# A change to a kernel

A Trainium2 kernel in raw Bass. Each change is traced through the code before it is run; then its result is given, and at the end why.

## The inputs

From the reference program:

~~~python
D_MODEL = 1024
BATCH = 1
SEQ = 256
DEPTH = 1
DEC_BATCH = 1
DEC_SEQ = 64
PAST_LEN = 512
CHUNK = 64
N_META = 16
Q_BLOCK = 128
M_HEADS = 4
M_DK = D_MODEL // M_HEADS
M_DV = D_MODEL // M_HEADS
M_QK = M_HEADS * M_DK
M_V = M_HEADS * M_DV
CONV_W = 4
A_HEADS = 8
NOPE_DIM = 128
ROPE_DIM = 64
V_HEAD = 128
Q_LORA = 3 * D_MODEL // 8
KV_LORA = D_MODEL // 4
ROPE_THETA = 10000.0
ATTN_SCALE = (NOPE_DIM + ROPE_DIM) ** -0.5
N_EXPERTS = 32
TOP_K = 4
D_FF = D_MODEL
SWIGLU_LIMIT = 7.0
SWIGLU_ALPHA = 1.702
MOE_BLOCK = 128
EPS = 1e-6
IN_SIZES = (2 * M_QK, M_V, M_V, M_HEADS, M_HEADS, Q_LORA, KV_LORA, ROPE_DIM, D_MODEL, D_MODEL)
IN_SPLITS = tuple(int(s) for s in np.cumsum(IN_SIZES)[:-1])
D_IN = int(sum(IN_SIZES))
kernel_name = 'hybrid_mlstm_mla_moe_stream_step'
~~~

The reference program's inputs, by name, type and shape:

~~~text
x_prompt: float32 [1, 256, 1024]
x_sample: float32 [1, 64, 1024]
cache_kv_latent: float32 [1, 1, 512, 256]
cache_k_rope: float32 [1, 1, 512, 64]
state_mlstm_C: float32 [1, 1, 4, 256, 256]
state_mlstm_n: float32 [1, 1, 4, 256]
state_mlstm_m: float32 [1, 1, 4]
state_conv: float32 [1, 1, 3, 2048]
meta_tokens: float32 [16, 1024]
g_mix_norm: float32 [1, 1024]
w_in: float32 [1, 1024, 6856]
b_if: float32 [1, 8]
w_conv: float32 [1, 4, 2048]
b_conv: float32 [1, 2048]
g_mh_norm: float32 [1, 1024]
w_proj_a: float32 [1, 1024, 1024]
g_q_norm: float32 [1, 384]
g_kv_norm: float32 [1, 256]
w_uq: float32 [1, 384, 1536]
w_uk: float32 [1, 256, 8, 128]
w_uv: float32 [1, 256, 8, 128]
w_proj_b: float32 [1, 1024, 1024]
w_out: float32 [1, 1024, 1024]
g_ffn_norm: float32 [1, 1024]
w_router: float32 [1, 1024, 32]
b_router: float32 [1, 32]
w_gate_up: float32 [1, 32, 1024, 2048]
b_gate_up: float32 [1, 32, 2048]
w_down: float32 [1, 32, 1024, 1024]
b_down: float32 [1, 32, 1024]
g_final_norm: float32 [1024]
~~~

## The kernel

This version passes the check below. Parts that the changes do not touch are left out, as marked.

~~~python
import concourse.bass as bass
import numpy as np
from concourse import mybir
from contextlib import ExitStack
F32 = mybir.dt.float32
I32 = mybir.dt.int32
U32 = mybir.dt.uint32
ALU = mybir.AluOpType
ACT = mybir.ActivationFunctionType
AX = mybir.AxisListType
D = 1024
KD = D // 128
TS, TM, TX = 64, 16, 256
TP = TM + TX
NT = TS + TP
PAST = 512
ROWS = [(0, 128), (128, 128), (256, NT - 256)]
CHUNKS = [(0, 64), (64, 16)] + [(80 + 64 * c, 64) for c in range(4)]
KEYS = [(64, 128), (192, 128), (320, 16), (0, 64)]
MH, AH = 4, 8
NOPE, ROPE, KVL, QL = 128, 64, 256, 384
NE, TOPK, BLK = 32, 4, 64
MAXB = NE + NT * TOPK // BLK
NB1 = MAXB + 2
# ... lines 25 to 30 left out
for _name, _n in [("ident", 128), ("ones", 128), ("below", 128), ("cos", NT), ("sin", NT), ("swap", 128),
                  ("mask", NT), ("expert", NE), ("block", NB1), ("lane", 1),
                  ("slot", BLK), ("thr", 6), ("pad", 3), ("tok4", 12)]:
# ... lines 34 to 38 left out
VEC_AT = {name: sum(n for _, n in VEC[:j]) for j, (name, _) in enumerate(VEC)}
VEC_N = sum(n for _, n in VEC)
def constants():
# ... lines 42 to 48 left out
    half = ROPE // 2
    pos = np.concatenate([TM + PAST + np.arange(TS), np.arange(TP)]).astype(np.float32)
    freq = np.float32(10000.0) ** (-np.arange(half, dtype=np.float32) / np.float32(half))
# ... lines 52 to 54 left out
    put("swap", np.kron(np.eye(2), np.roll(np.eye(ROPE), half, axis=0)))
# ... lines 56 to 59 left out
    put("expert", np.tile(np.arange(NE), (128, 1)))
    put("block", np.tile(np.arange(NB1), (128, 1)))
    p = np.arange(128)[:, None]
    put("lane", p % 32)
    put("slot", np.tile(np.arange(BLK), (128, 1)))
    put("thr", np.tile(np.array([-1] + [BLK * n for n in range(1, 6)]), (128, 1)))
    first = np.repeat([c0 for c0, _ in ROWS], TOPK)[None, :]
    put("tok4", TOPK * (first + p - NT))
    put("pad", np.concatenate([TOPK * NT + p % BLK, 2 * (TOPK * NT + p % BLK) + p // BLK,
                               np.where(p % BLK, 2 * NT, NT - 1)], axis=1))
    return c
PANELS = [("low", 0), ("kv", 1), ("uq0", 2), ("ukuv", 3), ("qk0", 0), ("qk1", 1), ("qk2", 0), ("uq1", 2), ("qk3", 1),
# ... lines 72 to 78 stand in the diff
            (pair[:, 2 * (TS + TM):2 * NT].rearrange("p (c h t) -> p c h t", c=4, h=2)[:, :, h, :],
             src[:, TS + TM:NT].rearrange("p (c t) -> p c t", c=4))]
FILL_AT = {"q": 0, "ql": 1, 0: 2, 5: 3, 6: 4, 7: 5}
FILL_MLA = [("qk", n) for n in range(1, 16)] + [("v", n) for n in range(8)]
def mla_fill(hp, at):
    if hp == 3:
        at = {6: None, 7: 6}.get(at, at)
    n = 6 * hp + FILL_AT[at] if at in FILL_AT else len(FILL_MLA)
# ... lines 87 to 97 left out
def job_list():
# ... lines 99 to 139 left out
    j += [("out", 0, 0), ("out", 0, 1), ("out", 1, 0), ("x1T", 0, 0), ("x1T", 0, 1), ("out", 1, 1), ("lg", 0)]
    j += [("out", 2, 0), ("x1T", 1, 0), ("x1T", 1, 1), ("out", 2, 1), ("x1T", 2, 0), ("lg", 1), ("x1T", 2, 1)]
    j += [("pos",), ("cntT",), ("lg", 2), ("pend",), ("tab",), ("be",)]
    return j
JOBS = job_list()
JOB = {name: n for n, name in enumerate(JOBS)}
assert len(JOB) == len(JOBS)
def qcol(col):
    return col if col < TS else col + 3
def build(nc, i, o, x_rows_dram, y_rows_dram):
    with ExitStack() as ctx:
        def sb(name, shape, dt=F32):
# ... lines 152 to 170 stand in the diff
        mst = sb("mst", [4, 16])
        wprev = sb("wprev", [128, 4, 6])
        colT = sb("colT", [128, 6, 3, 4])
# ... lines 174 to 199 stand in the diff
        kvrow = r3(r_kv[:, 2016:3296], 4)
        rq = r_kv[:, 3296:3632]
        rk = r_kv[:, 3632:3968]
        sq = r3(r_v[:, 0:5 * NT], 5)
        kr_raw = r_v[0:64, 5 * NT:6 * NT]
        kr_tmp = r_v[0:64, 6 * NT:7 * NT]
        eps_x = r_v[:, 6 * NT:7 * NT]
        r_x = r_v[:, 7 * NT:8 * NT]
        rows4 = r3(r_o[0:4, :], 8)
        R_IG, R_LF, R_B, R_A, R_DN, R_WK = (rows4[:, n, :] for n in range(6))
        R_MX, R_WI = wrow[:, 0, :], wrow[:, 1, :]
        krow = r3(scratch[:, 0:1024], 2)
        vrow = r3(scratch[:, 2048:3076], 2)
        def wib(h):
            return u_pad[:, h, 0:NT] if h < 2 else wib_hi[:, h - 2, :]
        sT = r3(scratch[:, 6792:6920], 2)
        junk = scratch[:, 7048:7304]
        wexp = r3(scratch[:, 7304:7432], 2)
        C = r3(r_c[:, 0:2056], 8)
        num = r_c[:, 2056:3084].rearrange("p (b h e) -> p b h e", b=2, h=2)
        qn = r3(scratch[:, 0:672], 2)
        qlat = r3(scratch[:, 672:2016], 2)
        qr = scratch[0:64, 2016:2688]
        qx = scratch[:, 2688:3024]
        olat = scratch[:, 3360:4704].rearrange("p (r h t) -> p r h t", r=2, h=2)
        prob = [scratch[:, 4704:5280], scratch[:, 5280:5856], r_c[:, 2816:3392]]
        pT = [r3(x, 5) for x in (scratch[:, 5856:6496], scratch[:, 6496:7136], r_c[:, 3392:4032])]
        qtmp = scratch[:, 7648:7984]
        cache_row = r3(r_c[:, 0:1024], 4)
        cache_lat = r3(r_c[:, 1280:2304], 2)
        cache_kr = r_c[0:64, 2304:2816]
        ovT = r3(r_o[:, :], KD)
        mixed = r3(r_kv[:, 0:KD * NT], KD)
# ... lines 233 to 241 stand in the diff
            tab_at[0] += n
            assert tab_at[0] <= 16 * (NT + 3)
            return r_qk[0:rows, a:a + n]
# ... lines 245 to 248 left out
        onehot = small(12 * NE).rearrange("p (t k e) -> p t k e", t=3, k=4)
        chosen = r3(small(3 * NE), 3)
        gate = r3(small(24), 3)
# ... lines 252 to 255 left out
        cmpT = small(NB1, NE)
        idxf = r3(small(2 * NB1), 2)
        idx = r3(small(2 * NB1), 2)
        now = small(2)
        val4 = small(12)
# ... lines 261 to 263 left out
        gmat = r3(small(3 * NE), 3)
# ... lines 265 to 267 left out
        start = small(NE)
        be = small(NB1)
        bei = small(NB1)
# ... lines 271 to 300 stand in the diff
        b_i, b_f, m_first = (vec[0:4, VEC_AT[n]:VEC_AT[n] + 1] for n in ("b_i", "b_f", "state_mlstm_m"))
        banks = [ctx.enter_context(nc.psum_tensor(f"bank{b}", [128, 512], F32)) for b in range(8)]
        bank_full = [sem(f"bank_full{b}") for b in range(8)]
        bank_free = [sem(f"bank_free{b}") for b in range(8)]
        def bank(name):
            return banks[JOB[name] % 8]
        def filled(eng, *name):
            n = JOB[name]
            eng.wait_ge(bank_full[n % 8], n // 8 + 1)
        def taken(eng, *name):
            n = JOB[name]
            eng.wait_ge(bank_free[n % 8], n // 8 + 1)
        ld_const, ld_vec, ld_mem, ld_late, ld_ident, ld_bgu = map(sem, (
            "ld_const", "ld_vec", "ld_mem", "ld_late", "ld_ident", "ld_bgu"))
# ... lines 315 to 320 stand in the diff
        dn_in = [sem(f"dn_in{n}") for n in range(4)]
        (cq_ready, kv_ready, kr_ready, low_v, low_s, conv_done, sig_ready, qk_ready,
         tail_done, pad_set, ones_set, n_set, lg_d, lg_a, gates_x, gates4, wprev_ready, e_ready, q_scaled, hs_v, hs_s,
         hn_ready, q_ready, pmax, pnorm, mix_a, x1_ss, x1_v, x1_s, x2_ready, chosen_set, gate_x, gate_e, moe_tab,
         stored, stored_c) = map(sem, (
# ... lines 326 to 328 left out
             "x1_ss", "x1_v", "x1_s", "x2_ready", "chosen_set", "gate_x", "gate_e", "moe_tab", "stored", "stored_c"))
        m_glu, gates_set, kr_in = sem("m_glu"), sem("gates_set"), sem("kr_in")
        root_set, num_clear = sem("root_set"), sem("num_clear")
        gates_out, mx_in, emat_set, wi_in = sem("gates_out"), sem("mx_in"), sem("emat_set"), sem("wi_in")
        w_rt_set, gT_full, gT_taken = map(sem, ("w_rt_set", "gT_full", "gT_taken"))
        (m_xrow, m_gath, m_xg, m_gt, m_sig, m_hid, m_yrow, m_gate, m_up, m_down, m_store, m_dve, m_pick, m_turn, m_hidT,
         fin_v, fin_ss, fin_s, fin_out, all_out) = map(sem, (
             "m_xrow", "m_gath", "m_xg", "m_gt", "m_sig", "m_hid", "m_yrow", "m_gate", "m_up", "m_down", "m_store",
             "m_dve", "m_pick", "m_turn", "m_hidT", "fin_v", "fin_ss", "fin_s", "fin_out", "all_out"))
        m_rows_in, m_read = sem("m_rows_in"), sem("m_read")
        x_sent, yrow_free = sem("x_sent"), sem("yrow_free")
        nblkT_set, cmpT_set, gates_norm, tab_d, idx_set, table_clear, be_set, idx_now = map(sem, (
            "nblkT_set", "cmpT_set", "gates_norm", "tab_d", "idx_set", "table_clear", "be_set",
            "idx_now"))
        bd_full, bd_free, pool_goes = sem("bd_full"), sem("bd_free"), sem("pool_goes")
        fin_y = [sem(f"fin_y{n}") for n in range(12)]
# ... lines 345 to 351 stand in the diff
        in_at = {"kv": (4488, 256)}
        for n in range(4):
            in_at[f"qk{n}"] = (512 * n, 512)
# ... lines 355 to 360 left out
        for name, p in PANELS:
            if name == "low":
                w_q = pslot(p, 2048).rearrange("p (n k c) -> p n k c", n=2, k=KD)
                loads[name] = []
            elif name in in_at:
                at, n = in_at[name]
                PV[name] = r3(pslot(p, 8 * n), 8)
                loads[name] = [(PV[name], w_in[:, :, at:at + n])]
# ... lines 369 to 382 left out
            slot_sum[p] += 16 * len(loads[name])
            need[name] = slot_sum[p]
        def panel_here(eng, name):
# ... lines 386 to 391 stand in the diff
            for n in range(4):
                ks = slice(2 * n, 2 * n + 2)
                sp.dma_start(first[:, ks, :], i["first"][:, ks, :]).then_inc(ld_first[n], 16)
            def panel(name):
                slot = dict(PANELS)[name]
                for dst, src in loads[name]:
                    sp.dma_start(dst, src).then_inc(slot_in[slot], 16)
# ... lines 399 to 407 left out
            sp.dma_start(b_router_b[:, :], i["b_router"].broadcast_to([128, NE])).then_inc(ld_mem, 16)
# ... lines 409 to 449 left out
            sp.dma_start(x1[64:80, 0, :], i["meta_tokens"]).then_inc(ld_x1, 16)
            sp.dma_start(x1[80:128, 0, :], i["x_prompt"][0, 0:48, :]).then_inc(ld_x1, 16)
            sp.dma_start(x1[:, 1, :], i["x_prompt"][0, 48:176, :]).then_inc(ld_x1, 16)
# ... lines 453 to 460 stand in the diff
            panel("wo0")
# ... lines 462 to 487 stand in the diff
            sp.wait_ge(m_up, 8 * nb)
            for r in range(4):
                if r < 3:
                    sp.wait_ge(m_store, 16 * done[r] + 16)
                else:
                    sp.wait_ge(m_store, 16 * nb)
                for t, (c0, m) in enumerate(ROWS):
# ... lines 495 to 506 left out
        @block.tensor
        def _(pe):
# ... lines 509 to 515 left out
            def group(out, pairs, **kw):
                for n, (l, r) in enumerate(pairs):
                    ins = pe.matmul(out, l, r, start=(n == 0), stop=(n == len(pairs) - 1), **kw)
                return ins
            def turn(out, src):
                return pe.transpose(out, src, ident[0:src.shape[0], 0:src.shape[0]])
            def warm(b, n):
                for _ in range(n):
                    pe.matmul(b[:, 0:128], ident, ident, start=True, stop=True, skip_group_check=True)
            def project(name, panel, at, m, src=xT, kk=KD):
                b = begin(*name)
                end(group(b[0:m, 0:NT], [(PV[panel][:, k, at:at + m], src[:, k, :]) for k in range(kk)]), *name)
            low = [begin("igfr"), begin("cq", 0)]
            pe.wait_ge(root_set, 1)
            for _ in range(9):
                pe.matmul(low[0][:, 0:128], set_ones, set_ones, start=True, stop=True, skip_group_check=True)
            for k in range(KD):
# ... lines 533 to 537 left out
                for n in range(2):
                    ins = pe.matmul(low[n][:, 0:NT], w_first[:, k, 128 * n:128 * n + 128], xg_mix[:, k, :],
                                    start=(k == 0), stop=(k == KD - 1), skip_group_check=True)
# ... lines 541 to 563 left out
            def fill(name):
                if name is None:
                    return
                kind, n = name
# ... lines 568 to 571 left out
            pe.wait_ge(xt_ready, KD)
# ... lines 573 to 581 left out
            def gates_columns():
                pe.wait_ge(gates4, 1)
                b = begin("cols")
                for c, (c0, m) in enumerate(CHUNKS):
                    for q, row in enumerate((R_A, R_DN, R_WK)):
                        at = 12 * c + 4 * q
                        ins = turn(b[0:m, at:at + 4], row[:, c0:c0 + m])
                end(ins, "cols")
            def values_out(hp):
                for c in range(6):
                    taken(pe, "ol", hp, c)
                for h in (0, 1):
                    b = begin("ov", hp, h)
                    at = 128 * (2 * hp + h)
                    end(group(b[:, 0:NT], [(PV["uv"][:, r, at:at + 128], olat[:, r, h, :]) for r in (0, 1)]),
                        "ov", hp, h)
            def keys_back(c):
                c0, m = CHUNKS[c]
                q0 = qcol(c0)
# ... lines 601 to 605 left out
            def values_back(c):
                c0, m = CHUNKS[c]
                q0 = qcol(c0)
# ... lines 609 to 614 left out
                for p in range(2):
                    for j in range(2):
                        for g in range(2):
                            h = p + 2 * g
                            ins = pe.matmul(b[at_heads(g, m), 64 * p:64 * p + m], qk[:, 8 + 2 * h + j, q0:q0 + m],
                                            qk[:, 2 * h + j, q0:q0 + m], start=(j == 0), stop=(j == 1),
                                            skip_group_check=True)
                end(ins, "s", c)
            panel_here(pe, "ukuv")
            for hp in range(4):
                w = f"uq{hp // 2}"
                panel_here(pe, w)
                for h in (0, 1):
                    at = 192 * (2 * (hp % 2) + h)
                    project(("qn", hp, h), w, at, 128, cq, 3)
                b = begin("qr", hp)
                for k in range(3):
                    for h in (0, 1):
                        at = 192 * (2 * (hp % 2) + h) + 128
# ... lines 634 to 658 left out
                def scores(hp, c):
# ... lines 660 to 662 left out
                    parts = [(cache_lat, 0, PAST, cache_kr), (lat, 0, TS, krT)] if c == 0 else \
# ... lines 664 to 714 left out
            def heads_turned(c):
# ... lines 716 to 718 left out
                for k in range(4):
                    src = num[:, c % 2, k // 2, 128 * (k % 2):128 * (k % 2) + 128]
# ... lines 721 to 727 left out
            for c, (c0, m) in enumerate(CHUNKS):
                q0 = qcol(c0)
# ... lines 730 to 821 left out
            def count(t):
                n = ROWS[t][1]
                pe.wait_ge(chosen_set, t + 1)
                pe.matmul(pos[:, NE * t:NE * t + NE], cst("below")[0:n, :], chosen[0:n, t, :], start=(t == 0), stop=True,
                          skip_group_check=True)
                ins = pe.matmul(pos[:, NE * (t + 1):4 * NE].rearrange("p (a e) -> p a e", e=NE), cst("ones")[0:n, :],
                                chosen[0:n, t:t + 1, :].broadcast_to([n, 3 - t, NE]), start=(t == 0), stop=(t == 2),
                                skip_group_check=True)
                if t == 2:
                    end(ins, "pos")
                ins = pe.matmul(cntT[0:NE, 0:1], chosen[0:n, t, :], cst("ones")[0:n, 0:1], start=(t == 0), stop=(t == 2))
# ... lines 833 to 840 left out
            end(group(b[0:NE, 0:1], [(cst("below")[0:NE, 0:NE], nblkT[:, :])]), "pend")
            keep_going(begin("tab"), 5)
            pe.wait_ge(tab_d, 1)
            pairs = [(inslot[0:m, 4 * t + k, :], spread[0:m, 4 * t + k, :]) for t, (_, m) in enumerate(ROWS)
                     for k in range(4)]
            b = begin("tab")
            for n, (l, r) in enumerate(pairs):
                for half_ in range(2):
                    ins = pe.matmul(b[BLK * half_:BLK * half_ + BLK, 0:NB1], l, r, start=(n == 0), stop=(n == len(pairs) - 1),
                                    skip_group_check=True)
# ... lines 851 to 853 left out
            end(group(b[:, 0:NB1], [(cst("ones")[0:NE, :], cmpT[:, :])]), "be")
            def down_bias(b, t, s):
                c0, m = ROWS[t]
                return pe.matmul(b[0:m, :], gateT[:, c0:c0 + m], bd_rows[:, 512 * s:512 * s + 512], start=True, stop=True)
            xt_bank, ht_bank, gate_bank, up_bank, out_bank = (banks[n] for n in range(5))
            def tokens_turned():
                for k in range(8):
                    ins = turn(xt_bank[:, BLK * k:BLK * k + BLK], xrow[:, 128 * k:128 * k + 128])
# ... lines 862 to 867 left out
            def half(bank, t):
                return bank[BLK * t:BLK * t + BLK, :]
            def bias(b):
                pe.wait_ge(m_pick, b + 1)
                for q in range(4):
# ... lines 873 to 892 stand in the diff
                    for s in range(2):
# ... lines 894 to 907 stand in the diff
                pe.wait_ge(gates_set, 1)
                for t, (c0, m) in enumerate(ROWS):
                    ins = turn(xt_bank[0:NE, c0:c0 + m], gmat[0:m, t, :])
# ... lines 911 to 913 left out
            nb = pe.value_load(nbi[0:1, 0:1].bitcast(I32), min_val=NE, max_val=MAXB)
# ... lines 915 to 918 left out
            for k in range(8):
# ... lines 920 to 923 left out
                    for n in range(4):
                        down_bias(banks[4 + n], n // 2, n % 2).then_inc(bd_full, 1)
                if k == 5:
# ... lines 927 to 938 stand in the diff
                pe.wait_ge(m_read, b + 1)
# ... lines 940 to 955 stand in the diff
            hidden_turned(last)
# ... lines 957 to 963 stand in the diff
            def step(ins):
                steps[0] += 1
                ins.then_inc(act_step, 1)
                act.wait_ge(act_step, steps[0])
# ... lines 968 to 971 left out
            def signal(ins, s, v):
                ins.then_inc(s, 1)
                act.wait_ge(s, v)
            def copy(out, src, scale=1.0):
                return act.activation(out, src, ACT.Copy, scale=scale)
# ... lines 977 to 1006 left out
            for n, r in enumerate((rk, rq)):
                signal(act.activation(r, r, ACT.Sqrt), low_s, n + 1)
            def sigmoid_qk(n):
# ... lines 1010 to 1012 left out
                signal(act.activation(sig[:, n % 2, :], qk[:, n, :], ACT.Sigmoid), sig_ready, n + 1)
            act.wait_ge(pad_set, 1)
            def fill(name):
                if name is None:
                    return
                kind, n = name
# ... lines 1019 to 1055 left out
            for hp in range(4):
# ... lines 1057 to 1069 left out
                for c in range(8):
                    if c < 6:
# ... lines 1072 to 1075 left out
                        parts = [(0, PAST), (PAST, TS)] if c == 0 else [(0, CHUNKS[c][0] + m - TS)]
# ... lines 1077 to 1194 left out
            nb = act.value_load(nbi[0:1, 0:1].bitcast(I32), min_val=NE, max_val=MAXB)
# ... lines 1196 to 1201 left out
            with act.Fori(0, nb) as b:
                act.wait_ge(m_gt, b + 1)
                act.activation(sg, gt, ACT.Sigmoid, scale=ALPHA).then_inc(m_sig, 1)
# ... lines 1205 to 1207 left out
                copy(hidT[:, :, :], banks[1][:, :].rearrange("p (j s) -> p j s", j=4)).then_inc(m_hidT, 1)
                act.wait_ge(m_down, 4 * b + 4)
                copy(yrow, banks[4][:, :]).then_inc(m_yrow, 1)
# ... lines 1211 to 1230 left out
        def _(dve):
            steps = [0]
            def step(ins):
                steps[0] += 1
                ins.then_inc(dve_step, 1)
                dve.wait_ge(dve_step, steps[0])
# ... lines 1237 to 1240 left out
            def signal(ins, s, v):
                ins.then_inc(s, 1)
                dve.wait_ge(s, v)
            def ts(out, a, s1, op0, s2=None, op1=ALU.bypass):
                return dve.tensor_scalar(out, a, s1, s2, op0, op1)
            def tt(out, a, b, op):
                return dve.tensor_tensor(out, a, b, op)
# ... lines 1248 to 1302 left out
            def gates_chunk(c):
# ... lines 1304 to 1306 left out
                new = 8 if c == 0 else c + 1
# ... lines 1308 to 1312 left out
            def cols_out():
                filled(dve, "cols")
                p = bank(("cols",))
                def cols(c, g):
                    m, at, heads = CHUNKS[c][1], 12 * c, slice(0, 4) if g == 0 else slice(2, 4)
# ... lines 1318 to 1336 left out
            def fill(name):
                if name is None:
                    return
                kind, n = name
# ... lines 1341 to 1358 left out
            for hp in range(4):
# ... lines 1360 to 1384 left out
                for c in range(9):
                    if c < 6:
                        u, m = 6 * hp + c, CHUNKS[c][1]
                        s = st[0:2 * m, u % 3, :]
                        parts = [PAST, TS] if c == 0 else [CHUNKS[c][0] + m - TS]
# ... lines 1390 to 1433 left out
            def weigh(c):
                c0, m = CHUNKS[c]
                q0 = qcol(c0)
# ... lines 1437 to 1505 left out
            step(dve.memset(gate[:, 2, :], 0.0))
            step(dve.memset(gsum[:, 0:3], 1.0))
            signal(dve.memset(onehot[:, 2, :, :], 0.0), table_clear, 1)
# ... lines 1509 to 1514 left out
            def x1_scale(t):
# ... lines 1516 to 1518 left out
                signal(ts(r, r, 1.0 / D, ALU.mult, EPS, ALU.add), x1_v, t + 1)
                dve.wait_ge(x1_s, t + 1)
                step(dve.reciprocal(r, r))
            def x2_rows(t):
                m = ROWS[t][1]
                signal(stt(x2[0:m, t, :], x1[0:m, t, :], ss[0:m, 8 + t:9 + t], g_ffn_b[0:m, :], ALU.mult, ALU.mult),
                       x2_ready, t + 1)
            def choose(t):
                m = ROWS[t][1]
                filled(dve, "lg", t)
                take(stt(logit[0:m, t, :], bank(("lg", t))[0:m, 0:NE], ss[0:m, 8 + t:9 + t], b_router_b[0:m, :],
                         ALU.mult, ALU.add), "lg", t)
# ... lines 1531 to 1533 left out
                step(tt(onehot[0:m, t, :, :], cst("expert")[0:m, :].unsqueeze(1).broadcast_to([m, 4, NE]),
                        topif[0:m, t, 0:4].unsqueeze(2).broadcast_to([m, 4, NE]), ALU.is_equal))
                signal(dve.tensor_reduce(chosen[0:m, t, :], onehot[0:m, t, :, :].rearrange("p k e -> p e k"),
                                         AX.X, ALU.add), chosen_set, t + 1)
# ... lines 1538 to 1544 stand in the diff
            x2_rows(0)
            out_rows(1)
            x1_scale(1)
            x2_rows(1)
# ... lines 1549 to 1557 left out
            thr = cst("thr")
            take(tt(cmp6[0:NE, 0, :], bank(("cntT",))[0:NE, 0:1].broadcast_to([NE, 6]), thr[0:NE, :], ALU.is_gt), "cntT")
            signal(dve.tensor_reduce(nblkT, cmp6[0:NE, 0, :], AX.X, ALU.add), nblkT_set, 1)
            step(tt(cmp6, pos[:, 3 * NE:4 * NE].unsqueeze(2).broadcast_to([128, NE, 6]),
                    thr.unsqueeze(1).broadcast_to([128, NE, 6]), ALU.is_gt))
            step(dve.tensor_reduce(nblk, cmp6, AX.X, ALU.add))
            step(dve.tensor_tensor_scan(pend, cst("ones")[:, 0:NE], nblk, 0.0, ALU.mult, ALU.add))
            step(tt(start, pend, nblk, ALU.subtract))
            take(stt(posm, start.unsqueeze(1).broadcast_to([128, 3, NE]), float(BLK),
                     pos[:, 0:3 * NE].rearrange("p (t e) -> p t e", t=3), ALU.mult, ALU.add), "pos")
            step(tt(prod, onehot, posm.unsqueeze(2).broadcast_to([128, 3, 4, NE]), ALU.mult))
            step(dve.tensor_reduce(dest, prod, AX.X, ALU.add))
            d12 = dest.rearrange("p t k -> p (t k)")
            step(ts(blkc, d12, 1.0 / BLK, ALU.mult, -0.4921875, ALU.add))
# ... lines 1572 to 1585 stand in the diff
            take(tt(pendT, bank(("pend",))[0:NE, 0:1], nblkT, ALU.add), "pend")
            signal(ts(cmpT, cst("block", NE), pendT, ALU.is_ge), cmpT_set, 1)
            step(ts(start[0:1, :], start[0:1, :], 1.0, ALU.subtract, 0.0, ALU.max))
            step(dve.tensor_copy(firsti[0:1, :].bitcast(I32), start[0:1, :]))
            step(dve.tensor_copy(nbi[0:1, 0:1].bitcast(I32), pend[0:1, NE - 1:NE]))
            filled(dve, "tab")
            tab = bank(("tab",))
            step(ts(idxf[0:BLK, 0, :], tab[0:BLK, 0:NB1], cst("pad", BLK)[:, 0:1], ALU.add, 0.25, ALU.mult))
            step(ts(idxf[0:BLK, 0, :], idxf[0:BLK, 0, :], -0.375, ALU.add, 12582912.0, ALU.add))
            step(ts(idxf[0:BLK, 0, :], idxf[0:BLK, 0, :], 12582912.0, ALU.subtract, cst("pad", BLK)[:, 2:3], ALU.min))
            signal(dve.tensor_copy(idx[0:BLK, 0, :].bitcast(U32), idxf[0:BLK, 0, :]), idx_set, 1)
            filled(dve, "be")
            take(ts(be, bank(("be",))[:, 0:NB1], float(NE - 1), ALU.min), "be")
            signal(dve.tensor_copy(bei[0:1, :].bitcast(I32), be[0:1, :]), moe_tab, 1)
            dve.wait_ge(stored, 16 * 6)
            lane = cst("lane").broadcast_to([128, BLK])
            signal(ts(pick, lane, be[:, 0:1], ALU.is_equal), m_pick, 1)
            take(ts(idxf[:, 1, :], tab[:, 0:NB1], 2.0, ALU.mult, cst("pad")[:, 1:2], ALU.add), "tab")
            signal(dve.tensor_copy(idx[:, 1, :].bitcast(U32), idxf[:, 1, :]), idx_set, 2)
            for t in range(3):
# ... lines 1606 to 1613 stand in the diff
                x = x1[0:m, t, 512 * s:512 * s + 512]
                dve.wait_ge(bd_full, n + 1)
                signal(tt(x, banks[4 + n % 4][0:m, :], x, ALU.add), bd_free, n + 1)
            step(tt(later, turn_of.unsqueeze(2).broadcast_to([128, 3, 4, 4]),
                    cst("block")[:, 0:4].unsqueeze(1).unsqueeze(3).broadcast_to([128, 3, 4, 4]), ALU.is_equal))
            step(tt(later, later, gate[:, :, 0:4].unsqueeze(2).broadcast_to([128, 3, 4, 4]), ALU.mult))
# ... lines 1620 to 1626 stand in the diff
                dve.wait_ge(m_up, 8 * b + 8)
                ts(up, banks[3][:, :], LIMIT, ALU.min, -LIMIT, ALU.max).then_inc(m_read, 1)
                dve.wait_ge(m_sig, b + 1)
                dve.wait_ge(m_gt, b + 1)
                tt(gt, gt, sg, ALU.mult).then_inc(m_dve, 1)
# ... lines 1632 to 1641 stand in the diff
                ins = stt(x1[0:m, t, :], y_turn(t, r), gate_by[0:m, t, r:r + 1], x1[0:m, t, :], ALU.mult, ALU.add)
                if r < 3:
                    step(ins)
                else:
                    signal(ins, fin_sum, t + 1)
            def fin_mean(t):
                m = ROWS[t][1]
                r = ss[0:m, 12 + t:13 + t]
                dve.wait_ge(fin_ss, t + 1)
                signal(ts(r, r, 1.0 / D, ALU.mult, EPS, ALU.add), fin_v, t + 1)
            def fin_scale(t):
                m = ROWS[t][1]
# ... lines 1654 to 1659 stand in the diff
                    add_turn(t, r)
            add_turn(0, 3)
            add_turn(1, 3)
            fin_mean(0)
# ... lines 1664 to 1669 left out
        @block.gpsimd
        def _(pool):
            pool.memset(u_pad[:, :, 67:70], 0.0).then_inc(pad_set, 1)
# ... lines 1673 to 1675 left out
            for k in range(KD):
                pool.tensor_tensor(xT[:, k, :], xg_mix[:, k, :], r_x, ALU.mult).then_inc(xt_ready, 1)
            def store(dst, src, s=stored):
                pool.dma_start(dst, src).then_inc(s, 16)
            for t, (c0, m) in enumerate(KEYS):
# ... lines 1681 to 1687 left out
            def gate_rows_out():
                pool.wait_ge(gates4, 1)
                pool.dma_start(y_rows_dram[0:8, 0:NT].rearrange("(q h) t -> h q t", q=2), wrow[:, :, :]).then_inc(gates_out, 16)
                pool.wait_ge(gates_out, 16)
                for g in range(2):
                    pool.dma_start(emat[64 * g:64 * g + 64, :, :],
                                   y_rows_dram[2 * g:2 * g + 2, 0:NT].unsqueeze(0).broadcast_to([64, 2, NT])).then_inc(mx_in, 16)
                pool.dma_start(wib_hi[:, :, :], y_rows_dram[6:8, 0:NT].unsqueeze(0).broadcast_to([128, 2, NT])).then_inc(wi_in, 16)
            for n in range(16):
# ... lines 1697 to 1699 left out
                pool.tensor_copy(tail[:, 0, :, n], u_pad[:, n % 2, 64:67])
                pool.tensor_copy(tail[:, 1, :, n], u_pad[:, n % 2, 339:342]).then_inc(tail_done, 1)
            pool.wait_ge(tail_done, 16)
            pool.wait_ge(qk_ready, 16)
            pool.dma_start(u_pad[:, :, 0:NT], y_rows_dram[4:6, 0:NT].unsqueeze(0).broadcast_to([128, 2, NT])
# ... lines 1705 to 1728 left out
            for t, (c0, m) in enumerate(ROWS):
                pool.wait_ge(x2_ready, t + 1)
# ... lines 1731 to 1739 left out
            nb = pool.value_load(nbi[0:1, 0:1].bitcast(I32), min_val=NE, max_val=MAXB)
            pool.sem_inc(yrow_free, 1)
# ... lines 1742 to 1744 left out
            with pool.Fori(0, nb) as b:
# ... lines 1746 to 1763 left out
                pool.sem_inc(yrow_free, 1)
            pool.wait_ge(m_store, 16 * nb)
            pool.wait_ge(m_xrow, 16 * nb + 32)
# ... lines 1767 to 1817 left out
~~~

## The check

Each version is built for the chip and then run in the instruction-level simulator with its race detector on. The run must end, and the outputs must be finite and agree with the reference within bounds. A version can fail by a data race, a semaphore race, a deadlock, NaN or inf, wrong values, a read of memory that it has not written, or a refusal by the build. The simulator fills memory that was never written with NaN and refuses most reads of bytes that still belong to an earlier tile.

## Change 1, to the kernel above

~~~diff
--- before.py
+++ after.py
@@ -72,7 +72,10 @@
           ("v0", 0), ("v1", 1), ("g2", 2), ("o0", 0), ("o1", 1), ("pb0", 0), ("g3", 1), ("pb1", 2), ("g0", 0), ("pa0", 1),
           ("g1", 2), ("pa1", 0), ("wo0", 1), ("wo1", 2)]
 SLOT = 4096
-UPSLOT, DNSLOT = [4, 5, 3, 0], [1, 2]
+PIECE, HOMES = 2048, 16
+USE = [("up", 0), ("down", 0), ("down", 1), ("down", 2), ("up", 1), ("down", 3)] + [("up", k) for k in range(2, 8)]
+def home(e, n):
+    return (12 * e + n) % HOMES
 def by_chunk(pair, h, src):
     return [(pair[:, TS * h:TS * h + TS], src[:, 0:TS]),
             (pair[:, 2 * TS + TM * h:2 * TS + TM * h + TM], src[:, TS:TS + TM]),
@@ -152,19 +155,23 @@
             return ctx.enter_context(nc.sbuf_tensor(name, shape, dt))
         def sem(name):
             return ctx.enter_context(nc.semaphore(name))
-        ring = sb("ring", [128, 6 * SLOT])
-        r_xt = sb("r_xt", [128, KD * NT])
-        r_o = sb("r_o", [128, KD * NT])
-        r_kv = sb("r_kv", [128, 3968])
+        def r3(ap, a):
+            return ap.rearrange("p (a b) -> p a b", a=a)
+        ring = sb("ring", [128, HOMES * PIECE])
+        spare = ring[:, 12 * PIECE:HOMES * PIECE]
+        r_xt, r_v, r_o = (spare[:, KD * NT * n:KD * NT * (n + 1)] for n in range(3))
+        stage = sb("stage", [128, 4, 1024])
+        r_kv = stage[:, :, :].rearrange("p a b -> p (a b)")[:, 0:3968]
         r_qk = sb("r_qk", [128, 16 * (NT + 3)])
-        r_v = sb("r_v", [128, KD * NT])
+        r_rt = sb("r_rt", [128, 256])
         r_c = sb("r_c", [128, 4112])
         const = sb("const", [128, CONST_N])
         bgu = sb("bgu", [128, 512])
         vec = sb("vec", [128, VEC_N])
         b_router_b = sb("b_router_b", [128, NE])
-        u_pad = sb("u_pad", [128, 2, NT + 6])
-        sig = sb("sig", [128, 2, NT + 3])
+        usig = sb("usig", [128, 4 * NT + 18])
+        u_pad = r3(usig[:, 0:2 * NT + 12], 2)
+        sig = r3(usig[:, 2 * NT + 12:4 * NT + 18], 2)
         tail = sb("tail", [128, 2, 3, 16])
         tailrow = sb("tailrow", [96, 128])
         ss = sb("ss", [128, 16])
@@ -174,26 +181,25 @@
         hs = sb("hs", [128, 8, 2])
         nrow = sb("nrow", [8, 2, 128])
         st = sb("st", [128, 3, 8])
-        wrow = sb("wrow", [4, 2, NT])
-        emat = sb("emat", [128, 2, NT])
-        wib_hi = sb("wib_hi", [128, 2, NT])
+        rowt = sb("rowt", [128, 2048])
+        emat = r3(rowt[:, 0:2 * NT], 2)
+        wib_hi = r3(rowt[:, 2 * NT:4 * NT], 2)
+        wrow = r3(rowt[0:4, 4 * NT:6 * NT], 2)
         def cst(name, rows=128):
             at, n = CONST_AT[name]
             return const[0:rows, at:at + n]
-        def r3(ap, a):
-            return ap.rearrange("p (a b) -> p a b", a=a)
         ident = cst("ident")
-        scratch = ring[:, 4 * SLOT:6 * SLOT]
+        scratch = ring[:, 0:2 * SLOT]
         first = r3(scratch[:, 0:KD * (NT + 256)], KD)
         x_raw, w_first = first[:, :, 0:NT], first[:, :, NT:NT + 256]
         xg_mix = r3(scratch[:, KD * (NT + 256):KD * (NT + 256) + KD * NT], KD)
         x_sq = r_qk[:, 0:KD * NT]
         set_ones = scratch[:, 2 * SLOT - 128:2 * SLOT]
-        bd_rows = r_v[0:NE, 0:1024]
+        bd_rows = rowt[0:NE, 1024:2048]
         xT = r3(r_xt[:, :], KD)
         qk = r3(r_qk[:, :], 16)
         vT = r3(r_v[:, :], KD)
-        oT = r3(ring[:, 3 * SLOT:3 * SLOT + KD * NT], KD)
+        oT = r3(ring[:, 2 * SLOT:2 * SLOT + KD * NT], KD)
         cq = r3(r_kv[:, 0:1008], 3)
         lat = r3(r_kv[:, 1008:1680], 2)
         krT = r_kv[0:64, 1680:2016]
@@ -233,9 +239,9 @@
         x1 = r3(r_c[:, 0:3072], 3)
         x2 = r3(r_qk[:, 0:3072], 3)
         x1T = r3(r_o[:, :], KD)
-        g_ffn_b = r_v[:, 1216:2240]
-        g_fin_b = r_xt[:, 0:1024]
-        w_rt = r3(r_xt[:, 1024:1280], KD)
+        g_ffn_b = rowt[:, 0:1024]
+        g_fin_b = rowt[:, 0:1024]
+        w_rt = r3(r_rt[:, :], KD)
         tab_at = [3072]
         def small(n, rows=128):
             a = tab_at[0]
@@ -271,30 +277,25 @@
         nbi = small(2)
         firsti = small(NE)
         pick = small(BLK)
-        inslot = r3(r_kv[:, 0:12 * BLK], 12)
-        inblk = r3(r_kv[:, 1536:1536 + 12 * NB1], 12)
-        spread = r3(r_o[:, 384:384 + 12 * NB1], 12)
-        prod = r_o[:, 0:384].rearrange("p (t k e) -> p t k e", t=3, k=4)
-        cmp6 = r_v[:, 2240:2240 + NE * 6].rearrange("p (e n) -> p e n", n=6)
-        xg = r3(r_kv[:, 0:512], 8)
-        hidT = r3(r_kv[:, 512:1024], 4)
-        gt = r_kv[:, 1024:1536]
-        up = r_kv[:, 2048:2560]
-        sg = r_o[:, 0:512]
-        gateT = r_o[0:NE, 2048:2048 + NT]
-        hid = r_v[:, 0:512]
-        xrow = r_v[0:BLK, 1216:2240]
-        yrow = r_xt[:, 1280:1792]
-        def up_w(k):
-            at = UPSLOT[k // 2] * SLOT + 2 * D * (k % 2)
-            return ring[:, at:at + 2 * D]
+        inslot = r3(usig[:, 0:12 * BLK], 12)
+        spread = r3(r_c[:, 3072:3072 + 12 * NB1], 12)
+        prod = usig[:, 768:1152].rearrange("p (t k e) -> p t k e", t=3, k=4)
+        prod_g = r_c[:, 3072:3456].rearrange("p (t k e) -> p t k e", t=3, k=4)
+        cmp6 = r_c[:, 3920:3920 + NE * 6].rearrange("p (e n) -> p e n", n=6)
+        xg = r3(r_qk[:, 0:512], 8)
+        hidT = r3(r_qk[:, 512:1024], 4)
+        gt = r_qk[:, 1024:1536]
+        up = r_qk[:, 1536:2048]
+        sg = r_qk[:, 2048:2560]
+        hid = r_qk[:, 2560:3072]
+        gateT = r_c[0:NE, 3584:3584 + NT]
+        xrow = usig[0:BLK, 0:1024]
+        yrow = r_c[:, 3072:3584]
+        def piece(e, n):
+            return ring[:, PIECE * home(e, n):PIECE * home(e, n) + PIECE]
         def y_turn(t, r):
-            n = 3 * r + t
-            at = 4 * SLOT + D * n if n < 8 else 3 * SLOT + D * (n - 8)
+            at = D * (3 * r + t)
             return ring[0:ROWS[t][1], at:at + D]
-        def dn_w(j):
-            at = DNSLOT[j // 2] * SLOT + 2 * D * (j % 2)
-            return ring[:, at:at + 2 * D].rearrange("p (s f) -> p s f", s=2)
         V_GMIX, V_BCONV, V_WCONV, V_GMH, V_GQ, V_GKV, V_N0, V_GFFN = (VEC_AT[n] for n in (
             "g_mix_norm", "b_conv", "w_conv", "g_mh_norm", "g_q_norm", "g_kv_norm", "state_mlstm_n", "g_ffn_norm"))
         convst = r3(vec[:, VEC_AT["state_conv"]:VEC_AT["state_conv"] + 48], 3)
@@ -315,6 +316,7 @@
         ld_first = [sem(f"ld_first{n}") for n in range(4)]
         ld_w_q, xg_even, xg_odd, sq_odd, sq_sum, x_var, x_root, xt_ready = map(sem, (
             "ld_w_q", "xg_even", "xg_odd", "sq_odd", "sq_sum", "x_var", "x_root", "xt_ready"))
+        ld_fin, staged = sem("ld_fin"), sem("staged")
         ld_cache, ld_x1, ld_C, stored_kv = sem("ld_cache"), sem("ld_x1"), sem("ld_C"), sem("stored_kv")
         slot_in = [sem(f"slot_in{n}") for n in range(4)]
         up_in = [sem(f"up_in{n}") for n in range(8)]
@@ -345,7 +347,7 @@
         fin_sum = sem("fin_sum")
         dve_step, act_step = sem("dve_step"), sem("act_step")
         def pslot(slot, n):
-            return ring[:, slot * SLOT:slot * SLOT + n]
+            return ring[:, (3 + slot) * SLOT:(3 + slot) * SLOT + n]
         w_in = i["w_in"][0].rearrange("(k p) c -> p k c", p=128)
         sq_w = {n: i[w][0].rearrange("(k p) c -> p k c", p=128)
                 for n, w in (("pa", "w_proj_a"), ("pb", "w_proj_b"), ("wo", "w_out"))}
@@ -386,6 +388,12 @@
             eng.wait_ge(slot_in[dict(PANELS)[name]], need[name])
         gu = i["w_gate_up"][0].rearrange("e (k p) f -> p e k f", p=128)
         dn = i["w_down"][0].rearrange("e (j p s) f -> p e j (s f)", p=128, s=2)
+        def experts_of(eng, b):
+            e, e1 = (eng.value_load(bei[0:1, bass.ds(eng.snap(b + n), 1)].bitcast(I32), min_val=0, max_val=NE - 1)
+                     for n in (0, 1))
+            def four(expert, n):
+                return ring[:, bass.ds(eng.snap((3 * expert + n) % 4 * (4 * PIECE)), 4 * PIECE)]
+            return (None, None, four(e, 2)), (four(e1, 0), four(e1, 1)), e, e1
         block = ctx.enter_context(nc.Block())
         @block.sync
         def _(sp):
@@ -453,8 +461,12 @@
             sp.dma_start(x1[0:80, 2, :], i["x_prompt"][0, 176:256, :]).then_inc(ld_x1, 16)
             sp.dma_start(g_ffn_b, i["g_ffn_norm"].broadcast_to([128, D])).then_inc(ld_late, 16)
             sp.dma_start(bd_rows, i["b_down"][0]).then_inc(ld_late, 16)
+            def gate_up_in(e, k, src):
+                sp.dma_start(piece(e, k), src).then_inc(up_in[k], 16)
+            def down_in(e, j, src):
+                sp.dma_start(piece(e, 8 + j), src).then_inc(dn_in[j], 16)
             for k in range(4):
-                sp.dma_start(up_w(k), gu[:, 0, k, :]).then_inc(up_in[k], 16)
+                gate_up_in(0, k, gu[:, 0, k, :])
             filled(sp, "g", 3)
             panel("pa1")
             filled(sp, "ya", 3)
@@ -462,26 +474,41 @@
             filled(sp, "g", 7)
             panel("wo1")
             sp.dma_start(w_rt, i["w_router"][0].rearrange("(k p) e -> p k e", p=128)).then_inc(ld_late, 16)
-            sp.dma_start(g_fin_b, i["g_final_norm"].rearrange("(a d) -> a d", a=1).broadcast_to([128, D])
-                         ).then_inc(ld_late, 16)
             filled(sp, "ya", 7)
             for k in range(4, 8):
-                sp.dma_start(up_w(k), gu[:, 0, k, :]).then_inc(up_in[k], 16)
+                gate_up_in(0, k, gu[:, 0, k, :])
             filled(sp, "out", 2, 0)
             filled(sp, "out", 2, 1)
             for j in range(4):
-                sp.dma_start(dn_w(j).rearrange("p s f -> p (s f)"), dn[:, 0, j, :]).then_inc(dn_in[j], 16)
+                down_in(0, j, dn[:, 0, j, :])
+            for k in (0, 1):
+                gate_up_in(1, k, gu[:, 1, k, :])
+            filled(sp, "lg", 2)
+            for k in (2, 3):
+                gate_up_in(1, k, gu[:, 1, k, :])
+            sp.wait_ge(x2_ready, 3)
+            sp.dma_start(g_fin_b, i["g_final_norm"].rearrange("(a d) -> a d", a=1).broadcast_to([128, D])
+                         ).then_inc(ld_fin, 16)
             sp.wait_ge(moe_tab, 1)
-            with sp.Fori(1, NE) as e:
-                before = sp.value_load(firsti[0:1, bass.ds(e, 1)].bitcast(I32), min_val=0, max_val=MAXB)
-                for k in range(8):
-                    sp.wait_ge(m_up, before * 8 + k + 1)
-                    sp.dma_start(up_w(k), gu[:, bass.ds(e, 1), k, :].rearrange("p a f -> p (a f)")
-                                 ).then_inc(up_in[k], 16)
+            def last_block(e):
+                return sp.value_load(firsti[0:1, bass.ds(e + 1, 1)].bitcast(I32), min_val=0, max_val=MAXB)
+            def expert_in(e, phase, first_k=0):
+                old, before = last_block(e - 2) if first_k == 0 else None, last_block(e - 1)
+                for k in range(first_k, 8):
+                    if k < 4:
+                        sp.wait_ge(m_down, old * 4 + k + 1)
+                    else:
+                        sp.wait_ge(m_up, before * 8 + k - 3)
+                    gate_up_in(phase, k, gu[:, bass.ds(e, 1), k, :].rearrange("p a f -> p (a f)"))
                 for j in range(4):
-                    sp.wait_ge(m_down, before * 4 + j + 1)
-                    sp.dma_start(dn_w(j).rearrange("p s f -> p (s f)"),
-                                 dn[:, bass.ds(e, 1), j, :].rearrange("p a f -> p (a f)")).then_inc(dn_in[j], 16)
+                    sp.wait_ge(m_up, before * 8 + j + 5)
+                    down_in(phase, j, dn[:, bass.ds(e, 1), j, :].rearrange("p a f -> p (a f)"))
+            expert_in(1, 1, 4)
+            expert_in(2, 2)
+            expert_in(3, 3)
+            with sp.Fori(0, NE // 4 - 1) as n:
+                for phase in range(4):
+                    expert_in(sp.snap(4 * n + 4 + phase), phase)
             nb = sp.value_load(nbi[0:1, 0:1].bitcast(I32), min_val=NE, max_val=MAXB)
             done = [sp.value_load(firsti[0:1, NE - 3 + r:NE - 2 + r].bitcast(I32), min_val=0, max_val=MAXB)
                     for r in range(3)]
@@ -873,20 +900,25 @@
                     pe.matmul(half(gate_bank if q < 2 else up_bank, q % 2), pick[32 * q:32 * q + 32, :],
                               bgu[32 * q:32 * q + 32, :],
                               start=True, stop=False, skip_group_check=True)
-            def gate_up(k, e):
-                pe.wait_ge(up_in[k], 16 * e + 16)
-                w = up_w(k)
+            def gate_up(k, left, right):
+                parts = (left, right)
                 if k < 7:
                     for q in range(4):
                         ins = pe.matmul(half(gate_bank if q < 2 else up_bank, q % 2), xg[:, k, :],
-                                        w[:, 512 * q:512 * q + 512], start=False, stop=False, skip_group_check=True)
+                                        parts[q % 2](q // 2), start=False, stop=False, skip_group_check=True)
                     ins.then_inc(m_up, 1)
                     return
-                for bank_, q0, done in ((gate_bank, 0, m_gate), (up_bank, 2, m_up)):
+                for bank_, g, done in ((gate_bank, 0, m_gate), (up_bank, 1, m_up)):
                     for t in range(2):
-                        ins = pe.matmul(half(bank_, t), xg[:, 7, :], w[:, 512 * (q0 + t):512 * (q0 + t) + 512],
-                                        start=False, stop=True, skip_group_check=True)
+                        ins = pe.matmul(half(bank_, t), xg[:, 7, :], parts[t](g), start=False, stop=True,
+                                        skip_group_check=True)
                     ins.then_inc(done, 1)
+            def fixed(e, n):
+                p = piece(e, n)
+                return [lambda g, t=t: p[:, 1024 * g + 512 * t:1024 * g + 512 * t + 512] for t in range(2)]
+            def moving(fours, n, u):
+                w, s = fours[n // 4][:, PIECE * (n % 4):PIECE * (n % 4) + PIECE], stage[:, u % 4, :]
+                return [lambda g: w[:, 1024 * g:1024 * g + 512], lambda g: s[:, 512 * g:512 * g + 512]]
             def hidden_turned(b):
                 pe.wait_ge(m_hid, b + 1)
                 for j in range(2):
@@ -894,14 +926,12 @@
                         at = 128 * (2 * j + s)
                         ins = turn(ht_bank[:, at:at + 128], hid[:, 256 * j + s:256 * j + 256:2])
                 ins.then_inc(m_turn, 1)
-            def down(j, e):
-                pe.wait_ge(dn_in[j], 16 * e + 16)
-                w = dn_w(j)
-                h = j // 2
+            def down(j, left, right):
+                h, parts = j // 2, (left, right)
                 for s in range(2):
                     for t in range(2):
                         ins = pe.matmul(half(out_bank, t), hidT[:, 2 * (j % 2) + s, BLK * h:BLK * h + BLK],
-                                        w[:, s, 512 * t:512 * t + 512], start=(j == 0 and s == 0),
+                                        parts[t](s), start=(j == 0 and s == 0),
                                         stop=(j == 3 and s == 1), skip_group_check=True)
                 ins.then_inc(m_down, 1)
             def gates_turned():
@@ -927,12 +957,12 @@
                     pe.wait_ge(bd_free, 2)
                     for n in range(4, 6):
                         down_bias(banks[n], n // 2, n % 2).then_inc(bd_full, 1)
-                gate_up(k, 0)
+                pe.wait_ge(up_in[k], 16)
+                gate_up(k, *fixed(0, k))
             pe.wait_ge(bd_free, 6)
             last = pe.snap(nb - 1)
             with pe.Fori(0, last) as b:
-                e = pe.value_load(bei[0:1, bass.ds(b, 1)].bitcast(I32), min_val=0, max_val=NE - 1)
-                e1 = pe.value_load(bei[0:1, bass.ds(pe.snap(b + 1), 1)].bitcast(I32), min_val=0, max_val=NE - 1)
+                own, new, _, _ = experts_of(pe, b)
                 pe.wait_ge(m_xrow, 16 * b + 32)
                 pe.sem_inc(m_rows_in, 1)
                 tokens_turned()
@@ -940,16 +970,15 @@
                 bias(b + 1)
                 hidden_turned(b)
                 pe.wait_ge(m_xg, b + 2)
-                gate_up(0, e1)
-                pe.wait_ge(m_hidT, b + 1)
-                pe.wait_ge(yrow_free, b + 1)
-                down(0, e)
-                down(1, e)
-                down(2, e)
-                gate_up(1, e1)
-                down(3, e)
-                for k in range(2, 8):
-                    gate_up(k, e1)
+                for u, (kind, n) in enumerate(USE):
+                    if u == 1:
+                        pe.wait_ge(m_hidT, b + 1)
+                        pe.wait_ge(yrow_free, b + 1)
+                    pe.wait_ge(staged, 12 * b + u + 1)
+                    if kind == "up":
+                        gate_up(n, *moving(new, n, u))
+                    else:
+                        down(n, *moving(own, 8 + n, u))
             pe.wait_ge(m_xrow, 16 * nb + 16)
             pe.sem_inc(m_rows_in, 1)
             tokens_turned()
@@ -957,7 +986,8 @@
             pe.wait_ge(m_hidT, nb)
             pe.wait_ge(yrow_free, nb)
             for j in range(4):
-                down(j, NE - 1)
+                pe.wait_ge(dn_in[j], 16 * NE)
+                down(j, *fixed(NE - 1, 8 + j))
         @block.scalar
         def _(act):
             steps = [0]
@@ -1538,7 +1568,7 @@
                 signal(ts(gate[0:m, t, 0:4], top[0:m, t, 0:4], top[0:m, t, 0:1], ALU.subtract), gate_x, t + 1)
             out_rows(0)
             dve.wait_ge(ld_mem, 16)
-            dve.wait_ge(ld_late, 64)
+            dve.wait_ge(ld_late, 48)
             g_ffn = vec[:, V_GFFN:V_GFFN + 8].unsqueeze(2).broadcast_to([128, 8, NE])
             signal(tt(w_rt, w_rt, g_ffn, ALU.mult), w_rt_set, 1)
             x1_scale(0)
@@ -1572,14 +1602,14 @@
             step(ts(blkc, blkc, 12582912.0, ALU.add))
             step(ts(blkc, blkc, 12582912.0, ALU.subtract))
             step(stt(slotc, blkc, -float(BLK), d12, ALU.mult, ALU.add))
-            step(tt(inblk, cst("block").unsqueeze(1).broadcast_to([128, 12, NB1]),
+            step(tt(spread, cst("block").unsqueeze(1).broadcast_to([128, 12, NB1]),
                     blkc.unsqueeze(2).broadcast_to([128, 12, NB1]), ALU.is_equal))
             step(tt(later, dest.unsqueeze(3).broadcast_to([128, 3, 4, 4]), dest.unsqueeze(2).broadcast_to([128, 3, 4, 4]),
                     ALU.is_gt))
             step(dve.tensor_reduce(turn_of, later, AX.X, ALU.add))
             step(tt(val4, cst("tok4"), slotc, ALU.subtract))
             step(tt(val4, val4, turn_of.rearrange("p t k -> p (t k)"), ALU.add))
-            step(tt(spread, inblk, val4.unsqueeze(2).broadcast_to([128, 12, NB1]), ALU.mult))
+            step(tt(spread, spread, val4.unsqueeze(2).broadcast_to([128, 12, NB1]), ALU.mult))
             signal(tt(inslot, cst("slot").unsqueeze(1).broadcast_to([128, 12, BLK]),
                       slotc.unsqueeze(2).broadcast_to([128, 12, BLK]), ALU.is_equal), tab_d, 1)
             filled(dve, "pend")
@@ -1606,8 +1636,8 @@
                 dve.wait_ge(gate_e, t + 1)
             step(dve.reciprocal(gsum[:, 0:3], gsum[:, 0:3]))
             step(tt(gate[:, :, 0:4], gate[:, :, 0:4], gsum[:, 0:3].unsqueeze(2).broadcast_to([128, 3, 4]), ALU.mult))
-            step(tt(prod, onehot, gate[:, :, 0:4].unsqueeze(3).broadcast_to([128, 3, 4, NE]), ALU.mult))
-            signal(dve.tensor_reduce(gmat, prod.rearrange("p t k e -> p t e k"), AX.X, ALU.add), gates_set, 1)
+            step(tt(prod_g, onehot, gate[:, :, 0:4].unsqueeze(3).broadcast_to([128, 3, 4, NE]), ALU.mult))
+            signal(dve.tensor_reduce(gmat, prod_g.rearrange("p t k e -> p t e k"), AX.X, ALU.add), gates_set, 1)
             for n in range(6):
                 t, s = n // 2, n % 2
                 m = ROWS[t][1]
@@ -1620,7 +1650,7 @@
             step(dve.tensor_reduce(gate_by, later, AX.X, ALU.add))
             nb = dve.value_load(nbi[0:1, 0:1].bitcast(I32), min_val=NE, max_val=MAXB)
             dve.wait_ge(moe_tab, 1)
-            with dve.Fori(0, nb) as b:
+            def glu(b):
                 dve.wait_ge(m_gate, b + 1)
                 ts(gt, banks[2][:, :], LIMIT, ALU.min).then_inc(m_gt, 1)
                 ts(pick, lane, be[:, bass.ds(dve.snap(b + 1), 1)], ALU.is_equal).then_inc(m_pick, 1)
@@ -1632,10 +1662,36 @@
                 dve.wait_ge(m_read, b + 1)
                 dve.wait_ge(m_dve, b + 1)
                 stt(hid, up, 1.0, gt, ALU.add, ALU.mult).then_inc(m_hid, 1)
+            def stage_right(b, u, own, new, e, e1):
+                kind, n = USE[u]
+                if kind == "up":
+                    dve.wait_ge(up_in[n], 16 * e1 + 16)
+                    src = new[n // 4]
+                else:
+                    dve.wait_ge(dn_in[n], 16 * e + 16)
+                    src = own[2]
+                if u >= 4:
+                    was, m = USE[u - 4]
+                    if was == "up":
+                        dve.wait_ge(m_up, 8 * b + m + 9)
+                    else:
+                        dve.wait_ge(m_down, 4 * b + m + 1)
+                src = r3(src[:, PIECE * (n % 4):PIECE * (n % 4) + PIECE], 4)[:, 1:4:2, :]
+                dve.tensor_copy(r3(stage[:, u % 4, :], 2), src).then_inc(staged, 1)
+            last = dve.snap(nb - 1)
+            with dve.Fori(0, last) as b:
+                glu(b)
+                own, new, e, e1 = experts_of(dve, b)
+                for u in range(12):
+                    stage_right(b, u, own, new, e, e1)
+                dve.wait_ge(staged, 12 * b + 12)
                 dve.wait_ge(m_hid, b + 1)
                 dve.wait_ge(m_pick, b + 2)
                 dve.wait_ge(moe_tab, 1)
                 dve.nop()
+            glu(last)
+            dve.wait_ge(m_hid, nb)
+            dve.wait_ge(m_pick, nb + 1)
             def add_turn(t, r):
                 m = ROWS[t][1]
                 dve.wait_ge(fin_y[3 * r + t], 16)
@@ -1654,6 +1710,7 @@
                 r = ss[0:m, 12 + t:13 + t]
                 dve.wait_ge(fin_s, t + 1)
                 step(dve.reciprocal(r, r))
+                dve.wait_ge(ld_fin, 16)
                 signal(stt(x1[0:m, t, :], x1[0:m, t, :], r, g_fin_b[0:m, :], ALU.mult, ALU.mult), fin_out, t + 1)
             for r in range(3):
                 for t in range(3):
~~~

### Trace

1. The diff in order.
- `USE`, `PIECE`, `HOMES`, `home`: sixteen 2048-float pieces, expert e part n at (12e+n)%16.
- Buffers: `ring` is 32768 floats. `r_xt`, `r_v`, `r_o` move into pieces 12-15, `r_kv` into `stage`, `u_pad`/`sig` into `usig`, `emat`/`wib_hi`/`wrow` into `rowt`; `r_rt` is new.
- Aliases: `scratch` is pieces 0-3, `oT` 4-5, `bd_rows`, `g_ffn_b`, `g_fin_b` in `rowt`, router temporaries in `usig` and `r_c`, block buffers in `r_qk`.
- `ld_fin`, `staged` are new; `pslot` is pieces 6-11; `experts_of` is new.
- SP: expert 0 and part of expert 1 are loaded early; `expert_in` runs for 1 to 31.
- PE: in the loop, `gate_up`/`down` take a left half from the ring and a right half from `stage`.
- DVE: `ld_late` 64 becomes 48, `inblk` goes, `prod_g` comes, `glu` and `stage_right` replace the loop body, `ld_fin` wait is added.

2. Space. `ring` grows by 8192 floats, and 3×2688 = 8064 go. `stage` adds 128, `r_rt` 256, `rowt` 2048 against 3×672 = 2016. `usig` is 1362 = 684+678. Growth is 544 floats, 2176 bytes a partition. The widths in `VEC` are not printed, so no exact sum can be formed.

3. Does early expert 0 land on live bytes? Up 0-3 are pieces 0-3, the scratch they used before. Up 4-5 are `oT`, up 6-7 panel slot 0, issued after `filled(sp, "ya", 7)`. Down 0-3 are pieces 8-11, panel slots 1 and 2 with `wo0` and `wo1`, issued after `filled(sp, "out", 2, 1)`. PE matmuls finish in program order, so the last `out` fill closes the panel readers.

4. Does early expert 1 land on live bytes? home(1,0..3) = 12..15. Pieces 12-13 cover floats 24576-28672, `r_xt` and the start of `r_v`, whose printed late tenants were all moved. Pieces 14-15 hold `x1T`, read by `lg`; `filled(sp, "lg", 2)` precedes k = 2, 3. Earlier readers are partly left out.

5. `rowt` and late loads. Three DMAs now raise `ld_late`: `g_ffn_b`, `bd_rows`, `w_rt`, so 48 is their full sum. `g_fin_b` overwrites `g_ffn_b` after `sp.wait_ge(x2_ready, 3)`, signalled by the last `x2_rows`; `ld_fin` guards its reader.

6. Router temporaries. NB1 = 55, so `spread` is r_c 3072-3732, `cmp6` 3920-4112, exactly the end of `r_c`. `prod_g` and `gateT` overlap `spread`, yet `filled(dve, "tab")` comes before `prod_g`, so PE has finished reading `spread`. `spread` as its own elementwise input keeps identical positions.

7. Piece reuse in `expert_in`. Part s replaces s-16. Up k<4 of e replaces down k of e-2: `m_down` old*4+k+1 is correct. Up k≥4 replaces up k-4 of e-1: before*8+k-3 is correct. Down j replaces up j+4 of e-1: before*8+j+5 is correct. Trips: phases 1, 2, 3, then 4n+4+phase for n=0..6, ending at 31. `firsti` index is at most 31. The `four(e,2)` offset (3e+2)%4*8192 matches home(e,8). The bytes are protected against overwriting.

8. Does staging reuse its four slots safely? At u≥4 the wait is m_up 8b+m+9, or m_down 4b+m+1, the right consumer of slot u%4. At u<4 the earlier reader is up 4-7 of the previous trip; `dve.wait_ge(m_up, 8 * b + 8)` in `glu` covers it. PE waits 12b+u+1. Right columns 512-1023 and 1536-2047 match `[:, 1:4:2, :]`. Final trip b = nb-2, then `glu(last)` supplies `m_hid` = nb for the tail.

9. Can it hang? In trip b with e1 new, e1's up needs downs of e1-2, done in an earlier trip, or ups of e1-1, also done in an earlier trip. Downs of e1 need ups of e1-1. No cycle appears among the printed waits.

10. Final `y_turn` uses pieces 0-5. Expert 30's downs sit in 0-3 and expert 31's ups 0-1 in 4-5. `sp.wait_ge(m_up, 8 * nb)` follows both on PE, while expert 31's downs are in 12-15.

11. Are the load semaphores still one load at a time? The old loop issued expert e's `up_in[k]` load after `m_up` before*8+k+1, so the preceding load on that semaphore had been waited for. Now `gate_up_in(0, 0, ...)` raises `up_in[0]` by 16. Later `gate_up_in(1, 0, ...)` raises the same semaphore by 16, the last waits before it being `filled(sp, "out", 2, 0)`, `filled(sp, "out", 2, 1)`. The PE wait `pe.wait_ge(up_in[k], 16)` comes later, after the routing tables. None of the SP waits printed between the two loads is on `up_in[0]`, and neither `out` fill depends on expert 0's weights. No wait on the semaphore itself stands between the two DMAs. k = 1, 2, 3 have the same gap.

12. Does one SP queue order the two? The Trainium skill's DMA page says completion is not FIFO per issuing engine, and that two DMAs in flight on one semaphore can satisfy a wait before the earlier one has landed, calling for a semaphore per in-flight slot. Queue order alone does not order them.

13. Does the loop repeat this? Take e-1 with one block b. Its ups finish in trip b-1, releasing `down_in` of e on `dn_in[j]` through `m_up` before*8+j+5. The DVE wait `dn_in[n]`, 16*(e-1)+16, for e-1 comes only in trip b. So e-1's and e's increments can coexist. Likewise up 1 of e+1 is released by down 1 of e-1 at u=2, while DVE first waits for up 1 of e at u=4; up 2 and up 3 follow suit (u=3 against 6, u=5 against 7). Up 0 is ordered inside the loop, since u=0 precedes u=1. The earlier lookahead broke the one-load-per-semaphore rule though the byte waits are right.

14. Ranking. The unordered increments on `up_in[1..3]` in the loop come first, because the code has no ordering. `dn_in` follows. Reading a piece not yet landed would be the consequence, but the faulty wait is met first. The forecast is a semaphore race; the remaining doubt is whether the detector takes same-queue DMAs as ordered.

Verdict before the run: it fails with a semaphore race (chance of passing: 25 in 100).

### Result

The version failed with a data race.

~~~text
RaceCondition: Single-core race (core 0)
WRITE(ring) without proper synchronization with prior op WRITE(ring) that updates slot_in3 to 32, but this WRITE only waited on slot_in3 >= 0. The prior op is SDMA packets on HWDGE queue of SP (qSPDynamicHW) engines 0,1,2,3,4,5,6,7,8,9,10,11,12,13,14,15 (#9 on engine 0).
Prior Instruction I-61 :  SP DMACopy out=[dt.float32@ring_set+26624:[[32768, 128], [1024, 2], [1, 1024]]] in=[dt.float32@in_w_uv_set:[[1024, 128], [131072, 2], [1, 1024]]] queue=qSPDynamicHW mode=Copy oob_is_err=True cce_op=AluOpType.bypass single_packet=False ant_dge_precooked=True  update:S[slot_in3]+=16
Current Instruction I-3440 : ACT Activation wait:S[bank_full1]>=1 out=[dt.float32@ring_set+27264:[[32768, 128], [1, 336]]] in=[dt.float32@bank1_set:[[512, 128], [1, 336]], 0, 1, 0] func=ActivationFunctionType.Square  update:S[cq_ready]++1
~~~

## Trying a fix

The prior write is SP's `uv` DMA: ring floats 26624 to 28672, raising `slot_in3` to 32. The current one is ACT's Square: 336 floats from 27264, the start of `r_v` and so of `sq`. It waits only on `bank_full1`. The changed `pslot` sends panel slot 3 to (3+3)*4096 = 24576, into pieces 12-13, where `r_xt` and `r_v` now live. Slot 3 formerly shared its place with `oT`; slots 0-2 match the new map. Slot 3 must follow `oT` to 2*`SLOT`, the later home of up 4-5. Another wait would not serve: panel and projections need both regions. Separately, step 13 rightly left loads unordered on `up_in` and `dn_in`; here SP waits for the previous load's full count before the next issue.

~~~diff
--- before.py
+++ after.py
@@ -348,5 +348,6 @@
         dve_step, act_step = sem("dve_step"), sem("act_step")
         def pslot(slot, n):
-            return ring[:, (3 + slot) * SLOT:(3 + slot) * SLOT + n]
+            at = (3, 4, 5, 2)[slot] * SLOT
+            return ring[:, at:at + n]
         w_in = i["w_in"][0].rearrange("(k p) c -> p k c", p=128)
         sq_w = {n: i[w][0].rearrange("(k p) c -> p k c", p=128)
@@ -483,7 +484,9 @@
                 down_in(0, j, dn[:, 0, j, :])
             for k in (0, 1):
+                sp.wait_ge(up_in[k], 16)
                 gate_up_in(1, k, gu[:, 1, k, :])
             filled(sp, "lg", 2)
             for k in (2, 3):
+                sp.wait_ge(up_in[k], 16)
                 gate_up_in(1, k, gu[:, 1, k, :])
             sp.wait_ge(x2_ready, 3)
@@ -500,7 +503,9 @@
                     else:
                         sp.wait_ge(m_up, before * 8 + k - 3)
+                    sp.wait_ge(up_in[k], 16 * e)
                     gate_up_in(phase, k, gu[:, bass.ds(e, 1), k, :].rearrange("p a f -> p (a f)"))
                 for j in range(4):
                     sp.wait_ge(m_up, before * 8 + j + 5)
+                    sp.wait_ge(dn_in[j], 16 * e)
                     down_in(phase, j, dn[:, bass.ds(e, 1), j, :].rearrange("p a f -> p (a f)"))
             expert_in(1, 1, 4)
~~~

Slot 3 becomes floats 8192 to 12288, apart from `scratch`, the other panels and `r_v`, and again shares with `oT` alone until up 4-5 arrive. Before expert e's load, SP waits for 16*e, the sum of loads 0 to e-1, so its increment follows those that PE or DVE counted. Earlier loads always land, so these waits cannot deadlock. No space is added. The moved `rowt` and `usig` tenants, whose left-out readers are unseen, are the chief remaining risk. Chance of passing: 66 in 100.

The patched version passed the check.

The run confirms that slot 3's new place and the added waits pass the check together; nothing was run on a chip. The move cures the overlap. That `oT` is written only after the last read of slot 3 rests on left-out lines and on the first kernel, which had the same sharing and passed. The semaphore waits are unproven, since no run tested them alone, or showed their fault. They give up issuing a load while the previous one on its semaphore is in flight; for up 0 in `expert_in` step 13 already finds that order present.

## Why change 1 failed

The rule is that two writes to the same bytes need an order between them, and each tenant's bytes must stay its own until its last reader. It comes from the race message and from the later read of `PV["uv"]` in `values_out`. Before the change `r_xt` and `r_v` were separate tensors. A chip would be harmed too: squares would overwrite weights, or a late load the squares.

The trace in hindsight. Step 1 wrote "`pslot` is pieces 6-11", which holds only for slots 0 to 2. Step 4 then asked about live bytes in pieces 12-15 for expert 1's loads, but did not test the panels against the new `r_xt` and `r_v`. The printed `("ukuv", 3)` and the four `slot_in` semaphores, put through `(3 + slot) * SLOT`, would have shown it.

Step 13 describes a separate fault: consecutive loads share `up_in` or `dn_in` without the next being ordered after the increments of the one before. An increment that a wait did not count is safe if ordered after that wait or after the increments it counted, and one queue by itself supplies neither. The panel overlap stopped the check first, so no run shows whether the detector would have reported it. The patched version orders those loads by SP's waits on `up_in` and `dn_in`.

Step 14 was wrong to rank that fault first.

To carry over. When separate buffers are folded into one tensor and a slot formula is shifted, evaluate the formula for every slot index in use and compare each range with every buffer placed there, including those live only early.
